# A change to a kernel

A Trainium2 kernel in raw Bass. Each change is traced through the code before it is run; then its result is given, and at the end why.

## The inputs

From the reference program:

~~~python
D_MODEL = 1024
BATCH = 1
SEQ = 512
DEPTH = 2
N_MIXERS = 3
N_HEADS = 8
HEAD_DIM = 128
WIDTH = N_HEADS * HEAD_DIM
ROPE_THETA = 10000.0
NORM_EPS = 1e-6
Q_BLOCK = 128
MOBA_BLOCK = 256
MOBA_TOPK = 3
MOBA_Q_CHUNK = 8
DIFF_SUB_DIM = HEAD_DIM // 2
DIFF_LAMBDA_STD = 0.1
kernel_name = "hybrid_moba_fox_diffattn_gated"
_drawn_inputs = setup_inputs
def setup_inputs(seed: int = 0) -> dict:
    key = jax.random.key(seed)
    ks = jax.random.split(key, 20)
    na, nbl, nc = _layers_of(0), _layers_of(1), _layers_of(2)
    f32 = jnp.float32
    w_in_scale = D_MODEL ** -0.5
    w_out_scale = WIDTH ** -0.5
    def gain(k, shape):
        return 1.0 + 0.02 * jax.random.normal(k, shape, f32)
    return {
        "x": jax.random.normal(ks[0], (BATCH, SEQ, D_MODEL), f32),
        "norm_g": gain(ks[1], (DEPTH, D_MODEL)),
        "w_out": jax.random.normal(ks[2], (DEPTH, WIDTH, D_MODEL), f32) * w_out_scale,
        "a_w_in": jax.random.normal(ks[3], (na, D_MODEL, 4 * WIDTH), f32) * w_in_scale,
        "a_q_norm": gain(ks[4], (na, HEAD_DIM)),
        "a_k_norm": gain(ks[5], (na, HEAD_DIM)),
        "b_w_in": jax.random.normal(ks[6], (nbl, D_MODEL, 4 * WIDTH + N_HEADS), f32) * w_in_scale,
        "b_f_bias": jax.random.uniform(ks[7], (nbl, N_HEADS), f32, minval=1.0, maxval=4.0),
        "b_q_norm": gain(ks[8], (nbl, HEAD_DIM)),
        "b_k_norm": gain(ks[9], (nbl, HEAD_DIM)),
        "c_w_in": jax.random.normal(ks[10], (nc, D_MODEL, 4 * WIDTH), f32) * w_in_scale,
        "c_q_norm": gain(ks[11], (nc, DIFF_SUB_DIM)),
        "c_k_norm": gain(ks[12], (nc, DIFF_SUB_DIM)),
        "c_lambda_q1": DIFF_LAMBDA_STD * jax.random.normal(ks[13], (nc, DIFF_SUB_DIM), f32),
        "c_lambda_k1": DIFF_LAMBDA_STD * jax.random.normal(ks[14], (nc, DIFF_SUB_DIM), f32),
        "c_lambda_q2": DIFF_LAMBDA_STD * jax.random.normal(ks[15], (nc, DIFF_SUB_DIM), f32),
        "c_lambda_k2": DIFF_LAMBDA_STD * jax.random.normal(ks[16], (nc, DIFF_SUB_DIM), f32),
        "c_subln": gain(ks[17], (nc, HEAD_DIM)),
    }
def setup_inputs(seed=0):
    import zlib
    import numpy as np
    out = dict(_drawn_inputs(seed))
    spreads = {}
    factors = {'norm_g': 5.593, 'a_q_norm': 8.0, 'a_k_norm': 8.0, 'b_q_norm': 8.0, 'b_k_norm': 8.0}
    for name, (base, spread) in spreads.items():
        noise = np.random.default_rng([zlib.crc32(name.encode()), seed]).standard_normal(out[name].shape)
        drawn = base * np.exp(spread * noise) if base else spread * noise
        out[name] = __import__('jax').numpy.asarray(drawn.astype(out[name].dtype))
    for name, factor in factors.items():
        out[name] = (out[name] * factor).astype(out[name].dtype)
    return out
~~~

## The kernel

This version passes the check below. Parts that the changes do not touch are left out, as marked.

~~~python
from contextlib import ExitStack
import concourse.bass as bass
import concourse.mybir as mybir
P = 128
SEQ = 512
DM = 1024
HEADS = 8
LAYERS = 2
TILES = SEQ // P
KC = DM // P
CH = 4 * P
OUT_CHUNKS = DM // CH
JOBS = HEADS + OUT_CHUNKS
WARM_UPS = 19
RAW = 4
EPS = 1e-6
SCALE = float(P) ** -0.5
MASKED = -3.0e38
TRI = sum(P * (t + 1) for t in range(TILES))
F32 = mybir.dt.float32
F32R = mybir.dt.float32r
BF16 = mybir.dt.bfloat16
ALU = mybir.AluOpType
ACT = mybir.ActivationFunctionType
AX = mybir.AxisListType
S_AT = {3: (3, 0), 2: (4, 0), 1: (5, 0), 0: (5, 256)}
T_ORDER = (3, 2, 1, 0)
PT_AT = {0: (3, 0), 1: (4, 0), 2: (5, 0), 3: (5, 256)}
P_COL = {t: sum(P * (u + 1) for u in range(t)) for t in range(TILES)}
PT_COL = {j: sum(SEQ - P * i for i in range(j)) for j in range(TILES)}
PT_GROUPS = ((0,), (1,), (2, 3))
def build_trunk(nc, x, norm_g, w_out, a_w_in, a_q_norm, a_k_norm, b_w_in, b_f_bias, b_q_norm,
                b_k_norm, rope_cos, rope_sin, out):
    with ExitStack() as ctx:
        def sb(name, shape, dt=F32):
            return ctx.enter_context(nc.sbuf_tensor(name, shape, dt))
        def sem(name):
            return ctx.enter_context(nc.semaphore(name))
        xs = sb("xs", [P, TILES, DM])
        hT_hi = sb("hT_hi", [P, KC, SEQ], F32R)
        hT_lo = sb("hT_lo", [P, KC, SEQ], F32R)
        w_raw = sb("w_raw", [P, RAW, CH])
        w_hi = sb("w_hi", [P, 2, KC, CH], F32R)
        w_lo = sb("w_lo", [P, 2, KC, CH], F32R)
        with nc.sbuf_tensor("first_raw", [P, KC, CH], F32) as first_raw, \
             nc.sbuf_tensor("wf_raw", [P, KC, HEADS], F32) as wf_raw, \
             nc.sbuf_tensor("gains", [P, 2, P], F32) as gains, \
             nc.sbuf_tensor("xn_2", [P, DM], F32) as xn_2:
            pass
        yT_hi = sb("yT_hi", [P, HEADS, SEQ], F32R)
# ... lines 51 to 53 left out
        v_hi = sb("v_hi", [P, 2, TILES, P], F32R)
        v_lo = sb("v_lo", [P, 2, TILES, P], F32R)
# ... lines 56 to 61 left out
        cos_t = sb("cos_t", [P, TILES, 2, P])
        sin_t = sb("sin_t", [P, TILES, 2, P])
        crows = sb("crows", [P, SEQ], F32R)
        pick = sb("pick", [P, 2, P], F32R)
        ident = sb("ident", [P, P])
        mask = sb("mask", [P, P])
        junk = sb("junk", [P, 4, P], BF16)
        onehot = sb("onehot", [P, HEADS])
        wf_hi = sb("wf_hi", [P, KC, HEADS], F32R)
        wf_lo = sb("wf_lo", [P, KC, HEADS], F32R)
        fbias = sb("fbias", [P, HEADS])
        flog = sb("flog", [P, 4, TILES, HEADS])
        ssx = sb("ssx", [P, TILES, 2])
        msx = sb("msx", [P, TILES])
        ssq = sb("ssq", [P, 2, 2])
        msq = sb("msq", [P, 2, 2])
# ... lines 78 to 83 left out
        banks = ctx.enter_context(nc.psum_tensor("banks", [P, 8, SEQ], F32))
        Z_BANK, QT_BANK, Y_BANK = 2, 6, 7
        LOGF_BANK, CUM_BANK = 3, 4
# ... lines 87 to 98 left out
        whi_set = sem("whi_set")
# ... lines 100 to 108 left out
        a_done = sem("a_done")
        ssq_set = sem("ssq_set")
        vhi_set = sem("vhi_set")
# ... lines 112 to 132 left out
        z_done = sem("z_done")
        ez_set = sem("ez_set")
        ez1_set = sem("ez1_set")
        gate_set = sem("gate_set")
        o_done = sem("o_done")
        x_added = sem("x_added")
        f_done = sem("f_done")
        f_step = sem("f_step")
        f_act = sem("f_act")
        cum_done = sem("cum_done")
        wf_split = sem("wf_split")
        chi_set = sem("chi_set")
        c_set = sem("c_set")
        pick_set = sem("pick_set")
        block = ctx.enter_context(nc.Block())
        def wait(eng, s, n):
            if not isinstance(n, int) or n > 0:
                eng.wait_ge(s, n)
        def f32(ap):
            return ap.bitcast(F32)
        def bcast(ap, n):
            return ap.unsqueeze(1).broadcast_to([ap.shape[0], n, ap.shape[1]])
        def unit_bank(c, t):
            return QT_BANK if c == 0 and t == 3 else t
        out_parts = [(unit_bank(c, t), t, slice(c * CH, (c + 1) * CH)) for c in range(OUT_CHUNKS) for t in range(TILES)]
        bank, t, cols = out_parts.pop()
        out_parts += [(bank, t, slice(cols.start, cols.start + CH // 2)),
                      (QT_BANK, t, slice(cols.start + CH // 2, cols.stop))]
        def normed(layer, t):
            if layer == 0 and t == 2:
                return xn_2[:, :]
            if t == 0 or (layer == 1 and t % 2 == 0):
                return qkn[:, :, :, :].rearrange("p a b n -> p (a b n)")
            return probs[:, 0:DM]
        def heads_loop(eng, layer, first, period, last):
            first(layer)
            period(layer, 0, 0)
            with eng.Fori(0, HEADS // 2 - 1) as i:
                for s in range(2):
                    period(layer, 2 * i + 1 + s, 1 - s)
            last(layer)
        @block.sync
        def _(sp):
            w_in = (a_w_in, b_w_in)
            def load_job(layer, h, src_of):
                j = JOBS * layer + h
                for k in range(KC):
                    if not isinstance(j, int) or j > 1 or k >= RAW:
                        sp.wait_ge(wlo_set, KC * j + k - RAW + 1)
                    load_chunk(w_raw[:, k % RAW, :], src_of(k), raw_in[k % RAW])
            def load_chunk(dst, src, loaded):
                if len(src.shape) == 3:
                    dst = dst.rearrange("p (g n) -> p g n", n=P)
                sp.dma_start(dst, src).then_inc(loaded, 16)
            def load_first(ks):
                for k in ks:
                    load_chunk(first_raw[:, k, :], head_src(0, 0)(k), first_in[k])
            def head_src(layer, h):
                def src(k):
                    rows = w_in[layer][0, k * P:(k + 1) * P, 0:4 * DM].rearrange("p (g n) -> p g n", g=4)
                    return rows[:, :, bass.ds(h * P, P)]
                return src
            def out_src(layer, c):
                return lambda k: w_out[layer, k * P:(k + 1) * P, c * CH:(c + 1) * CH]
            def load_x(t):
                sp.dma_start(xs[:, t, :], x[0, t * P:(t + 1) * P, :]).then_inc(x_in[t], 16)
            def load_tables():
                for m in range(2):
                    sp.dma_start(gains[:, m, :], (a_q_norm, a_k_norm)[m][0].partition_broadcast(P)).then_inc(tables_in, 16)
                sp.dma_start(cos_t[:, :, 1, :], rope_cos.rearrange("(t p) n -> p t n", p=P)).then_inc(tables_in, 16)
                sp.dma_start(sin_t[:, :, 1, :], rope_sin.rearrange("(t p) n -> p t n", p=P)).then_inc(tables_in, 16)
            def load_forget():
                sp.dma_start(wf_raw[:, :, :], b_w_in[0, :, 4 * DM:].rearrange("(k p) n -> p k n", p=P)).then_inc(small_in, 16)
                sp.dma_start(fbias[:, :], b_f_bias[0].partition_broadcast(P)).then_inc(small_in, 16)
# ... lines 207 to 229 left out
            for n, (_, t, cols) in enumerate(out_parts):
                sp.wait_ge(x_added, TILES * OUT_CHUNKS * (LAYERS - 1) + n + 1)
                sp.dma_start(out[0, t * P:(t + 1) * P, cols], xs[:, t, cols]).then_inc(out_saved, 16)
            sp.wait_ge(out_saved, 16 * len(out_parts))
        @block.tensor
        def _(pe):
            def three(dst, pairs, first, last):
                n = len(pairs)
                for m, ((ah, al), (bh, bl)) in enumerate(pairs):
                    pe.matmul(dst, ah, bh, start=first and m == 0, stop=False)
                    pe.matmul(dst, ah, bl, start=False, stop=False)
                    mm = pe.matmul(dst, al, bh, start=False, stop=last and m == n - 1)
                return mm
            def warm_up():
                for _ in range(WARM_UPS):
                    pe.transpose(banks[:, Y_BANK, 0:P], ident[:, :], ident[:, :])
            def turn_hidden(layer, t):
                n = TILES * layer + t
                buf = normed(layer, t)
                for half in range(2):
                    pe.wait_ge(xn_set, 2 * n + half + 1)
                    wait(pe, hTlo_set, 2 * (n - 1) + half + 1)
                    for k in range(4):
                        c = half * 4 + k
                        mm = pe.transpose(banks[:, QT_BANK + half, k * P:(k + 1) * P],
                                          buf[:, c * P:(c + 1) * P], ident[:, :])
                    mm.then_inc(hT_turned, 1)
            def qkv(layer, h, slot, t, halfway=None):
                a = TILES * (HEADS * layer + h) + t
                first_tile = isinstance(a, int) and a == 0
                if t == 0 and not first_tile:
                    wait(pe, wlo_set, KC * (JOBS * layer + h + 1))
                wait(pe, vlo_set, a - 1)
                for k in range(KC):
                    if k == KC // 2 and halfway:
                        halfway()
                    if isinstance(h, int) and h == 0 and k % 4 == 0:
                        pe.wait_ge(hTlo_set, 2 * (TILES * layer + t) + k // 4 + 1)
                    if first_tile:
                        pe.wait_ge(wlo_odd if k % 2 else wlo_set, k // 2 + 1 if k % 2 else k + 2)
                    mm = three(banks[:, t % 2, 0:3 * P],
                               [((hT_hi[:, k, t * P:(t + 1) * P], hT_lo[:, k, t * P:(t + 1) * P]),
                                 (w_hi[:, slot, k, 0:3 * P], w_lo[:, slot, k, 0:3 * P]))], k == 0, k == KC - 1)
                mm.then_inc(a_done, 1)
            def zproj(layer, h, slot):
                g = HEADS * layer + h
                wait(pe, gate_set, g)
                mm = three(banks[:, Z_BANK, :],
                           [((w_hi[:, slot, k, 3 * P:], w_lo[:, slot, k, 3 * P:]),
                             (hT_hi[:, k, :], hT_lo[:, k, :])) for k in range(KC)], True, True)
                mm.then_inc(z_done, 1)
            def turn_qk(layer, h):
                g = HEADS * layer + h
                pe.wait_ge(qkn_set, TILES * (g + 1))
                wait(pe, qkTlo_set, 2 * g)
                wait(pe, y_gated, g)
                for m in range(2):
                    for t in range(TILES):
                        mm = pe.transpose(banks[:, QT_BANK + m, t * P:(t + 1) * P], qkn[:, t, m, :], ident[:, :])
                    mm.then_inc(qk_turned, 1)
            def scores(layer, h, s):
                g = HEADS * layer + h
                pe.wait_ge(qkTlo_set, 2 * (g + 1))
                wait(pe, pTlo_set, 3 * g)
                if layer == 1:
                    pe.wait_ge(c_set, 1)
                    pe.wait_ge(pick_set, h + 1)
                for t in T_ORDER:
# ... lines 298 to 308 left out
                    if t != 1:
                        mm.then_inc(s_done, 1)
            def turn_probs(layer, h):
                g = HEADS * layer + h
                pe.wait_ge(probs_set, TILES * (g + 1))
                for js in PT_GROUPS:
                    for j in js:
                        bank, col = PT_AT[j]
                        for t in range(j, TILES):
                            mm = pe.transpose(banks[:, bank, col + (t - j) * P:col + (t - j + 1) * P],
                                              probs[:, P_COL[t] + j * P:P_COL[t] + (j + 1) * P], ident[:, :])
                    mm.then_inc(p_turned, 1)
            def values(layer, h, s):
                g = HEADS * layer + h
                pe.wait_ge(pTlo_set, 3 * (g + 1))
                pe.wait_ge(vlo_set, TILES * (g + 1))
                wait(pe, qkTlo_set, 2 * (g + 1))
                parts = ((v_hi, pT_hi), (v_hi, pT_lo), (v_lo, pT_hi))
                work = [(0, *parts[0]), *((j, *ab) for j in range(1, TILES) for ab in parts),
                        (0, *parts[1]), (0, *parts[2])]
                for n, (j, a, b) in enumerate(work):
                    w = SEQ - j * P
                    mm = pe.matmul(banks[:, Y_BANK, j * P:SEQ], a[:, s, j, :], b[:, PT_COL[j]:PT_COL[j] + w],
                                   start=n == 0, stop=n == len(work) - 1)
                mm.then_inc(y_done, 1)
            def project(layer, c, t, ks, first, last):
                mm = three(banks[:, unit_bank(c, t), :],
                           [((yT_hi[:, k, t * P:(t + 1) * P], yT_lo[:, k, t * P:(t + 1) * P]),
                             (w_hi[:, c, k, :], w_lo[:, c, k, :])) for k in ks], first, last)
                if last:
                    mm.then_inc(o_done, 1)
            def project_part(bank, t, cols):
                w = slice(cols.start - CH, cols.stop - CH)
                mm = three(banks[:, bank, 0:w.stop - w.start],
                           [((yT_hi[:, k, t * P:(t + 1) * P], yT_lo[:, k, t * P:(t + 1) * P]),
                             (w_hi[:, 1, k, w], w_lo[:, 1, k, w])) for k in range(HEADS)], True, True)
                mm.then_inc(o_done, 1)
            def logf():
                pe.wait_ge(wf_split, 2)
                for t in range(TILES):
                    mm = three(banks[:, LOGF_BANK, t * HEADS:(t + 1) * HEADS],
                               [((hT_hi[:, k, t * P:(t + 1) * P], hT_lo[:, k, t * P:(t + 1) * P]),
                                 (wf_hi[:, k, :], wf_lo[:, k, :])) for k in range(KC)], True, True)
                mm.then_inc(f_done, 1)
            def cumulate():
                pe.wait_ge(f_step, 4)
                pe.wait_ge(tri_set, 2)
                for t in range(TILES):
                    mm = pe.matmul(banks[0:HEADS, CUM_BANK, t * P:SEQ], flog[:, 3, t, :],
                                   sin_t[:, :, :, :].rearrange("p a b n -> p (a b n)")[:, 0:SEQ - t * P],
                                   start=t == 0, stop=t == TILES - 1)
                mm.then_inc(cum_done, 1)
            def first(layer):
                if layer == 0:
# ... lines 363 to 366 left out
                        qkv(layer, 0, 0, t, (lambda: turn_hidden(layer, t + 1)) if t + 1 < TILES else None)
                else:
                    qkv(layer, 0, 0, 0)
                    turn_hidden(layer, TILES - 1)
                    for t in range(1, TILES):
                        qkv(layer, 0, 0, t)
                if layer == 1:
                    logf()
                zproj(layer, 0, 0)
                if layer == 1:
                    cumulate()
                turn_qk(layer, 0)
            def period(layer, h, s):
                qkv(layer, h + 1, 1 - s, 0)
                scores(layer, h, s)
                qkv(layer, h + 1, 1 - s, 1)
                qkv(layer, h + 1, 1 - s, 2)
                turn_probs(layer, h)
                qkv(layer, h + 1, 1 - s, 3)
                values(layer, h, s)
                zproj(layer, h + 1, 1 - s)
                turn_qk(layer, h + 1)
            def last(layer):
                g = HEADS * (layer + 1)
                u = TILES * OUT_CHUNKS * layer
                h = HEADS - 1
                pe.wait_ge(wlo_set, KC * (JOBS * layer + HEADS + 1))
                pe.wait_ge(ylo_set, g - 1)
                pe.wait_ge(vlo_set, TILES * g)
# ... lines 396 to 406 left out
                for t in range(TILES):
                    project(layer, 0, t, [h], False, True)
                pe.wait_ge(wlo_set, KC * (JOBS * layer + HEADS + 2))
                for t in range(TILES):
                    pe.wait_ge(x_added, u + 1 + t)
# ... lines 412 to 421 left out
        def _(act):
            def split_w(layer, h, slot, ks):
                j = JOBS * layer + h
                for k in ks:
                    if k == 0:
                        if isinstance(h, int) and h < 2:
                            wait(act, o_done, TILES * (OUT_CHUNKS * (layer - 1) + h + 1))
                        else:
                            wait(act, z_done, HEADS * layer + h - 1)
                    raw = w_raw[:, k % RAW, :]
                    if isinstance(j, int) and j == 0:
                        raw = first_raw[:, k, :]
                        act.wait_ge(first_in[k], 16)
                    else:
                        act.wait_ge(raw_in[k % RAW], 16 * (2 * (j - 1) + k // RAW + 1))
                    act.activation(w_hi[:, slot, k, :], raw, ACT.Copy).then_inc(whi_set, 1)
            def square_x(layer, t):
                n = TILES * layer + t
                if layer == 0:
                    act.wait_ge(x_in[t], 16)
                else:
                    act.wait_ge(x_added, TILES * OUT_CHUNKS * layer - TILES + t + 1)
                act.activation(hT_hi[:, :, t * P:(t + 1) * P], xs[:, t, :].rearrange("p (k n) -> p k n", k=KC),
                               ACT.Square, scale=DM ** -0.5, accum_out=ssx[:, t, 0:1]).then_inc(xsq_set, 1)
            def split_hidden(layer, t):
                n = TILES * layer + t
                for half in range(2):
                    act.wait_ge(hT_turned, 2 * n + half + 1)
                    act.activation(hT_hi[:, 4 * half:4 * half + 4, t * P:(t + 1) * P],
                                   banks[:, QT_BANK + half, :].rearrange("p (k n) -> p k n", k=4),
                                   ACT.Copy).then_inc(hThi_set, 1)
            def read_qkv(layer, h, s, t):
                a = TILES * (HEADS * layer + h) + t
                act.wait_ge(a_done, a + 1)
                wait(act, rstd_set, a - 1)
                wait(act, ssq_set, a - 1)
                for m in range(2):
                    sq = act.activation(junk[:, 2 * (t % 2) + m, :], banks[:, t % 2, m * P:(m + 1) * P],
                                        ACT.Square, scale=SCALE, accum_out=ssq[:, t % 2, m:m + 1])
                sq.then_inc(ssq_set, 1)
                act.activation(v_hi[:, s, t, :], banks[:, t % 2, 2 * P:3 * P], ACT.Copy).then_inc(vhi_set, 1)
            def split_qk(layer, h):
                g = HEADS * layer + h
                for m in range(2):
                    act.wait_ge(qk_turned, 2 * g + m + 1)
                    act.activation(qkT_hi[:, m, :], banks[:, QT_BANK + m, :], ACT.Copy).then_inc(qkThi_set, 1)
            def exps(layer, h):
                g = HEADS * layer + h
                wait(act, p_turned, 3 * g)
                for n, t in enumerate(T_ORDER):
                    bank, col = S_AT[t]
                    w = P * (t + 1)
                    act.wait_ge(max_set, TILES * g + (n + 1 if n < 2 else TILES))
                    act.activation(probs[:, P_COL[t]:P_COL[t] + w], banks[:, bank, col:col + w], ACT.Exp,
                                   bias=negmax[:, t:t + 1], accum_out=rowsum[:, t:t + 1]).then_inc(exp_set, 1)
            def split_probs(layer, h):
                g = HEADS * layer + h
                for n, js in enumerate(PT_GROUPS):
                    w = sum(SEQ - j * P for j in js)
                    c = PT_COL[js[0]]
                    act.wait_ge(p_turned, 3 * g + n + 1)
                    act.activation(pT_hi[:, c:c + w], banks[:, PT_AT[js[0]][0], 0:w], ACT.Copy).then_inc(pThi_set, 1)
            def split_y(layer, h):
                g = HEADS * layer + h
                act.wait_ge(y_gated, g + 1)
                act.activation(yT_hi[:, bass.ds(h, 1), :].rearrange("p a n -> p (a n)"), gz[:, 1, :],
                               ACT.Copy).then_inc(yhi_set, 1)
            def exp_z(layer, h):
                g = HEADS * layer + h
                act.wait_ge(z_done, g + 1)
                wait(act, gate_set, g)
                act.activation(gz[:, 0, :], banks[:, Z_BANK, :], ACT.Exp, scale=-1.0).then_inc(ez_set, 1)
            def first(layer):
                if layer == 0:
# ... lines 496 to 503 left out
                    for t in range(TILES):
# ... lines 505 to 507 left out
                        if t + 2 < TILES:
                            split_hidden(layer, t + 2)
                        if t + 1 < TILES:
                            split_w(layer, 1, 1, (2 * t, 2 * t + 1))
                        else:
                            act.wait_ge(small_in, 32)
                            act.activation(wf_hi[:, :, :], wf_raw[:, :, :], ACT.Copy).then_inc(wf_split, 1)
                else:
                    read_qkv(layer, 0, 0, 0)
                    split_hidden(layer, TILES - 1)
                    for t in range(1, TILES):
                        split_w(layer, 1, 1, (2 * t - 2, 2 * t - 1))
                        read_qkv(layer, 0, 0, t)
                split_w(layer, 1, 1, (6, 7))
                if layer == 1:
                    act.wait_ge(f_step, 2)
                    act.activation(flog[:, 1, :, :], flog[:, 1, :, :], ACT.Exp, scale=-1.0).then_inc(f_act, 1)
                    act.wait_ge(f_step, 3)
                    act.activation(flog[:, 2, :, :], flog[:, 1, :, :], ACT.Ln).then_inc(f_act, 1)
                exp_z(layer, 0)
                if layer == 1:
                    act.wait_ge(cum_done, 1)
                    act.wait_ge(consts_set, 1)
                    act.activation(crows[0:HEADS, :], banks[0:HEADS, CUM_BANK, :], ACT.Copy,
                                   scale=-1.0).then_inc(chi_set, 1)
                split_qk(layer, 0)
            def period(layer, h, s):
# ... lines 535 to 545 left out
                exp_z(layer, h + 1)
            def last(layer):
                h = HEADS - 1
                exps(layer, h)
# ... lines 550 to 562 left out
        def _(dve):
            def norm_x(layer, t):
                n = TILES * layer + t
                buf = normed(layer, t)
                dve.wait_ge(xrs_set, n + 1)
                dve.wait_ge(gain_in[layer], 16)
                wait(dve, hT_turned, 2 * (n - 1) if layer or t == 3 else 0)
                for half in range(2):
                    cols = slice(half * DM // 2, (half + 1) * DM // 2)
                    dve.scalar_tensor_tensor(out=buf[:, cols], in0=xs[:, t, cols], scalar=ssx[:, t, 1:2],
                                             in1=gz[:, half, :], op0=ALU.mult, op1=ALU.mult).then_inc(xn_set, 1)
            def split_hidden(layer, t):
                n = TILES * layer + t
                for half in range(2):
                    dve.wait_ge(hThi_set, 2 * n + half + 1)
                    dst = slice(4 * half, 4 * half + 4), slice(t * P, (t + 1) * P)
                    dve.tensor_tensor(hT_lo[:, dst[0], dst[1]],
                                      banks[:, QT_BANK + half, :].rearrange("p (k n) -> p k n", k=4),
                                      f32(hT_hi[:, dst[0], dst[1]]), ALU.subtract).then_inc(hTlo_set, 1)
            def split_w_odd(ks):
                for k in ks:
                    dve.wait_ge(whi_set, k + 1)
                    dve.tensor_tensor(w_lo[:, 0, k, :], first_raw[:, k, :], f32(w_hi[:, 0, k, :]),
                                      ALU.subtract).then_inc(wlo_odd, 1)
            def rope_tables():
                dve.wait_ge(tables_in, 64)
                dve.tensor_scalar(gains[:, 0, :], gains[:, 0, :], SCALE, None, ALU.mult).then_inc(tables_set, 1)
                dve.wait_ge(tables_set, 1)
                half = P // 2
                for m in range(2):
                    for a in range(2):
                        last = dve.tensor_tensor(sin_t[:, :, m, a * half:(a + 1) * half],
                                                 sin_t[:, :, 1, a * half:(a + 1) * half],
                                                 bcast(gains[:, m, (1 - a) * half:(2 - a) * half], TILES), ALU.mult)
                last.then_inc(tables_set, 1)
            def rot_steps(layer, h, t):
                return 3 * (TILES * h + t) if layer == 0 else 3 * TILES * HEADS + TILES * h + t
            def read_qkv(layer, h, s, t):
                a = TILES * (HEADS * layer + h) + t
                qk = banks[:, t % 2, 0:2 * P].rearrange("p (m n) -> p m n", m=2)
                r = rot_steps(layer, h, t)
                dve.wait_ge(vhi_set, a + 1)
                wait(dve, qkn_set, a)
                if layer == 0:
                    dve.tensor_tensor(rot[:, 0], qk, cos_t[:, t], ALU.mult).then_inc(rot_set, 1)
                    swapped = banks[:, t % 2, 0:2 * P].rearrange("p (m a n) -> p m a n", m=2, a=2)[:, :, ::-1, :]
                    dve.tensor_tensor(rot[:, 1].rearrange("p m (a n) -> p m a n", a=2), swapped,
                                      sin_t[:, t].rearrange("p m (a n) -> p m a n", a=2), ALU.mult).then_inc(rot_set, 1)
                else:
                    dve.tensor_tensor(rot[:, 0], qk, cos_t[:, 0], ALU.mult).then_inc(rot_set, 1)
                dve.tensor_tensor(v_lo[:, s, t, :], banks[:, t % 2, 2 * P:3 * P], f32(v_hi[:, s, t, :]),
                                  ALU.subtract).then_inc(vlo_set, 1)
                if layer == 0:
                    dve.wait_ge(rot_set, r + 2)
                    dve.tensor_tensor(rot[:, 0], rot[:, 0], rot[:, 1], ALU.add).then_inc(rot_set, 1)
            def norm_qk(layer, h, t):
                a = TILES * (HEADS * layer + h) + t
                dve.wait_ge(rot_set, rot_steps(layer, h, t) + (3 if layer == 0 else 1))
                dve.wait_ge(rstd_set, a + 1)
                for m in range(2):
                    last = dve.tensor_scalar(qkn[:, t, m, :], rot[:, 0, m, :], rstd[:, t % 2, m:m + 1], None, ALU.mult)
                last.then_inc(qkn_set, 1)
            def split_qk(layer, h):
                g = HEADS * layer + h
                for m in range(2):
                    dve.wait_ge(qkThi_set, 2 * g + m + 1)
                    dve.tensor_tensor(qkT_lo[:, m, :], banks[:, QT_BANK + m, :], f32(qkT_hi[:, m, :]),
                                      ALU.subtract).then_inc(qkTlo_set, 1)
            def maxima(layer, h):
                g = HEADS * layer + h
                def mask_tile(n):
                    t = T_ORDER[n]
                    bank, col = S_AT[t]
                    block_at = banks[:, bank, col + P * t:col + P * (t + 1)]
                    dve.wait_ge(s_done, 3 * g + min(n, 2) + 1)
                    dve.tensor_tensor(block_at, block_at, mask[:, :], ALU.add).then_inc(mask_added, 1)
                wait(dve, exp_set, TILES * g)
                mask_tile(0)
                for n, t in enumerate(T_ORDER):
# ... lines 642 to 647 left out
            def normalise(layer, h):
                g = HEADS * layer + h
                for n, t in enumerate(T_ORDER):
                    dve.wait_ge(exp_set, TILES * g + n + 1)
                    dve.reciprocal(rinv[:, t:t + 1], rowsum[:, t:t + 1]).then_inc(rinv_set, 1)
                for n, t in enumerate(T_ORDER):
                    p = probs[:, P_COL[t]:P_COL[t] + P * (t + 1)]
                    dve.wait_ge(rinv_set, TILES * g + n + 1)
                    dve.tensor_scalar(p, p, rinv[:, t:t + 1], None, ALU.mult).then_inc(probs_set, 1)
            def split_probs(layer, h):
                g = HEADS * layer + h
                for n, js in enumerate(PT_GROUPS):
                    w = sum(SEQ - j * P for j in js)
                    c = PT_COL[js[0]]
                    dve.wait_ge(pThi_set, 3 * g + n + 1)
                    dve.tensor_tensor(pT_lo[:, c:c + w], banks[:, PT_AT[js[0]][0], 0:w], f32(pT_hi[:, c:c + w]),
                                      ALU.subtract).then_inc(pTlo_set, 1)
            def gate_y(layer, h):
                g = HEADS * layer + h
                dve.wait_ge(y_done, g + 1)
                dve.wait_ge(gate_set, g + 1)
                dve.tensor_tensor(gz[:, 1, :], banks[:, Y_BANK, :], gz[:, 1, :], ALU.mult).then_inc(y_gated, 1)
                dve.wait_ge(yhi_set, g + 1)
                row = bass.ds(h, 1)
                dve.tensor_tensor(yT_lo[:, row, :].rearrange("p a n -> p (a n)"), gz[:, 1, :],
                                  f32(yT_hi[:, row, :].rearrange("p a n -> p (a n)")),
                                  ALU.subtract).then_inc(ylo_set, 1)
            def silu(layer, h):
                g = HEADS * layer + h
                dve.wait_ge(ez_set, g + 1)
                dve.tensor_scalar(gz[:, 0, :], gz[:, 0, :], 1.0, None, ALU.add).then_inc(ez1_set, 1)
            def silu_part(layer, h, n):
                g = HEADS * layer + h
                part = gz[:, 0, n * P:(n + 1) * P]
                if n == 0:
                    dve.wait_ge(ez1_set, 5 * g + 1)
                dve.reciprocal(part, part).then_inc(ez1_set, 1)
                if n == 3:
                    dve.wait_ge(ez1_set, 5 * g + 5)
                    wait(dve, ylo_set, g)
                    dve.tensor_tensor(gz[:, 1, :], banks[:, Z_BANK, :], gz[:, 0, :], ALU.mult).then_inc(gate_set, 1)
            def set_pick(h, s):
                wait(dve, s_done, 3 * (HEADS + h - 1))
                dve.tensor_scalar(pick[:, s, :], ident[:, :], 0.0, onehot[:, bass.ds(h, 1)],
                                  ALU.mult, ALU.add).then_inc(pick_set, 1)
            def add_unit(layer, u):
                c, t = divmod(u, TILES)
                n = TILES * OUT_CHUNKS * layer + u
                dve.wait_ge(o_done, n + 1)
                part = xs[:, t, c * CH:(c + 1) * CH]
                dve.tensor_tensor(part, banks[:, unit_bank(c, t), :], part, ALU.add).then_inc(x_added, 1)
            def add_part(n, bank, t, cols):
                dve.wait_ge(o_done, TILES * OUT_CHUNKS * (LAYERS - 1) + n + 1)
                dve.tensor_tensor(xs[:, t, cols], banks[:, bank, 0:cols.stop - cols.start], xs[:, t, cols],
                                  ALU.add).then_inc(x_added, 1)
            def log_sigmoid():
                f, e, ln, lf = (flog[:, n] for n in range(4))
                dve.wait_ge(f_done, 1)
                dve.tensor_tensor(f, banks[:, LOGF_BANK, 0:TILES * HEADS].rearrange("p (t h) -> p t h", t=TILES),
                                  bcast(fbias[:, :], TILES), ALU.add).then_inc(f_step, 1)
                dve.wait_ge(f_step, 1)
                dve.scalar_tensor_tensor(out=e, in0=f, scalar=-1.0, in1=f, op0=ALU.mult,
                                         op1=ALU.max).then_inc(f_step, 1)
                dve.wait_ge(f_act, 1)
                dve.tensor_scalar(e, e, 1.0, None, ALU.add).then_inc(f_step, 1)
                dve.wait_ge(f_act, 2)
                dve.scalar_tensor_tensor(out=lf, in0=f, scalar=0.0, in1=ln, op0=ALU.min,
                                         op1=ALU.subtract).then_inc(f_step, 1)
            def first(layer):
                if layer == 0:
# ... lines 718 to 732 left out
                    norm_qk(layer, 0, 1)
                    split_hidden(layer, 3)
                    for t in range(2, TILES):
                        read_qkv(layer, 0, 0, t)
                        norm_qk(layer, 0, t)
                    dve.wait_ge(wf_split, 1)
                    dve.tensor_tensor(wf_lo[:, :, :], wf_raw[:, :, :], f32(wf_hi[:, :, :]),
                                      ALU.subtract).then_inc(wf_split, 1)
                else:
                    dve.wait_ge(qk_gain_in, 32)
                    dve.tensor_scalar(cos_t[:, 0, 0, :], cos_t[:, 0, 0, :], SCALE, None, ALU.mult).then_inc(tables_set, 1)
                    dve.wait_ge(tables_set, 4)
                    read_qkv(layer, 0, 0, 0)
                    norm_qk(layer, 0, 0)
                    split_hidden(layer, TILES - 1)
                    for t in range(1, TILES):
                        read_qkv(layer, 0, 0, t)
                        norm_qk(layer, 0, t)
                    log_sigmoid()
                    dve.wait_ge(consts_set, 1)
                    set_pick(0, 0)
                if layer == 1:
                    dve.wait_ge(chi_set, 1)
# ... lines 756 to 759 left out
            def period(layer, h, s):
# ... lines 761 to 779 left out
                split_qk(layer, h + 1)
            def last(layer):
                h = HEADS - 1
                silu(layer, h)
# ... lines 784 to 804 left out
        def _(pool):
            def split_w(layer, h, slot, ks, by=1):
                j = JOBS * layer + h
                for k in ks:
                    wait(pool, whi_set, KC * j + k + 1)
                    raw = first_raw[:, k, :] if isinstance(j, int) and j == 0 else w_raw[:, k % RAW, :]
                    pool.tensor_tensor(w_lo[:, slot, k, :], raw, f32(w_hi[:, slot, k, :]),
                                       ALU.subtract).then_inc(wlo_set, by)
            def rstd_x(layer, t):
                n = TILES * layer + t
                pool.wait_ge(xsq_set, n + 1)
                pool.tensor_tensor(msx[:, t:t + 1], ssx[:, t, 0:1], eps[:, 0:1], ALU.add).then_inc(xms_set, 1)
                pool.wait_ge(xms_set, n + 1)
                pool.tensor_tensor(ssx[:, t, 1:2], msx[:, t:t + 1], power[:, 0:1],
                                   ALU.pow).then_inc(xrs_set, 1)
            def rstd_qk(layer, h, t):
                a = TILES * (HEADS * layer + h) + t
                pool.wait_ge(ssq_set, a + 1)
                wait(pool, qkn_set, a - 1)
                pool.tensor_tensor(msq[:, t % 2, :], ssq[:, t % 2, :], eps[:, :], ALU.add).then_inc(msq_set, 1)
                pool.wait_ge(msq_set, a + 1)
                pool.tensor_tensor(rstd[:, t % 2, :], msq[:, t % 2, :], power[:, :], ALU.pow).then_inc(rstd_set, 1)
# ... lines 827 to 868 left out
            def period(layer, h, s):
                rstd_qk(layer, h + 1, 0)
                split_w(layer, h + 2, s, (0, 1, 2, 3))
                rstd_qk(layer, h + 1, 1)
                split_w(layer, h + 2, s, (4,))
                rstd_qk(layer, h + 1, 2)
                split_w(layer, h + 2, s, (5, 6, 7))
                rstd_qk(layer, h + 1, 3)
            def last(layer):
                split_w(layer, HEADS + 1, 1, range(KC))
                if layer + 1 < LAYERS:
                    for t in range(TILES):
                        split_w(layer + 1, 0, 0, (2 * t, 2 * t + 1))
                        rstd_x(layer + 1, t)
            for layer in range(LAYERS):
                heads_loop(pool, layer, first, period, last)
_INS = ["x", "norm_g", "w_out", "a_w_in", "a_q_norm", "a_k_norm", "b_w_in", "b_f_bias", "b_q_norm", "b_k_norm"]
_OUT = ((1, SEQ, DM), "float32")
def rope_constants():
    import numpy as np
    half = P // 2
    inv = 1.0 / np.float32(10000.0) ** (np.arange(0, P, 2, dtype=np.float32) / np.float32(P))
    ang = np.arange(SEQ, dtype=np.float32)[:, None] * inv.astype(np.float32)[None, :]
    cos, sin = np.cos(ang).astype(np.float32), np.sin(ang).astype(np.float32)
    assert cos.shape == (SEQ, half)
    return np.concatenate([cos, cos], 1), np.concatenate([-sin, sin], 1)
def kernel(**inputs):
# ... lines 896 to 902 left out
    for name, a in given.items():
        arrays[f"in_{name}_dram"] = a
        args.append(nc.dram_tensor(f"in_{name}_dram", a.shape, mybir.dt.from_np(a.dtype), kind="ExternalInput").ap())
    shape, dtype = _OUT
    args.append(nc.dram_tensor("out_0_dram", shape, mybir.dt.from_np(np.dtype(dtype)), kind="ExternalOutput").ap())
# ... lines 908 to 911 left out
~~~

## The check

Each version is built for the chip and then run in the instruction-level simulator with its race detector on. The run must end, and the outputs must be finite and agree with the reference within bounds. A version can fail by a data race, a semaphore race, a deadlock, NaN or inf, wrong values, a read of memory that it has not written, or a refusal by the build. The simulator fills memory that was never written with NaN and refuses most reads of bytes that still belong to an earlier tile.

## Change 1, to the kernel above

~~~diff
--- before.py
+++ after.py
@@ -9,6 +9,9 @@
 TILES = SEQ // P
 KC = DM // P
 CH = 4 * P
+QKV = HEADS
+Z_AT = HEADS + 3 * P
+WIDE = HEADS + CH
 OUT_CHUNKS = DM // CH
 JOBS = HEADS + OUT_CHUNKS
 WARM_UPS = 19
@@ -40,8 +43,8 @@
         hT_hi = sb("hT_hi", [P, KC, SEQ], F32R)
         hT_lo = sb("hT_lo", [P, KC, SEQ], F32R)
         w_raw = sb("w_raw", [P, RAW, CH])
-        w_hi = sb("w_hi", [P, 2, KC, CH], F32R)
-        w_lo = sb("w_lo", [P, 2, KC, CH], F32R)
+        w_hi = sb("w_hi", [P, 2, KC, WIDE], F32R)
+        w_lo = sb("w_lo", [P, 2, KC, WIDE], F32R)
         with nc.sbuf_tensor("first_raw", [P, KC, CH], F32) as first_raw, \
              nc.sbuf_tensor("wf_raw", [P, KC, HEADS], F32) as wf_raw, \
              nc.sbuf_tensor("gains", [P, 2, P], F32) as gains, \
@@ -65,10 +68,8 @@
         pick = sb("pick", [P, 2, P], F32R)
         ident = sb("ident", [P, P])
         mask = sb("mask", [P, P])
-        junk = sb("junk", [P, 4, P], BF16)
+        junk = sb("junk", [P, 2, P], BF16)
         onehot = sb("onehot", [P, HEADS])
-        wf_hi = sb("wf_hi", [P, KC, HEADS], F32R)
-        wf_lo = sb("wf_lo", [P, KC, HEADS], F32R)
         fbias = sb("fbias", [P, HEADS])
         flog = sb("flog", [P, 4, TILES, HEADS])
         ssx = sb("ssx", [P, TILES, 2])
@@ -136,7 +137,7 @@
         gate_set = sem("gate_set")
         o_done = sem("o_done")
         x_added = sem("x_added")
-        f_done = sem("f_done")
+        f_read = sem("f_read")
         f_step = sem("f_step")
         f_act = sem("f_act")
         cum_done = sem("cum_done")
@@ -158,6 +159,8 @@
         bank, t, cols = out_parts.pop()
         out_parts += [(bank, t, slice(cols.start, cols.start + CH // 2)),
                       (QT_BANK, t, slice(cols.start + CH // 2, cols.stop))]
+        def with_forget(layer, h):
+            return layer == 1 and isinstance(h, int) and h == 0
         def normed(layer, t):
             if layer == 0 and t == 2:
                 return xn_2[:, :]
@@ -260,6 +263,11 @@
                 if t == 0 and not first_tile:
                     wait(pe, wlo_set, KC * (JOBS * layer + h + 1))
                 wait(pe, vlo_set, a - 1)
+                w0 = QKV
+                if with_forget(layer, h):
+                    pe.wait_ge(wf_split, 2)
+                    wait(pe, f_read, t - 1)
+                    w0 = 0
                 for k in range(KC):
                     if k == KC // 2 and halfway:
                         halfway()
@@ -267,15 +275,15 @@
                         pe.wait_ge(hTlo_set, 2 * (TILES * layer + t) + k // 4 + 1)
                     if first_tile:
                         pe.wait_ge(wlo_odd if k % 2 else wlo_set, k // 2 + 1 if k % 2 else k + 2)
-                    mm = three(banks[:, t % 2, 0:3 * P],
+                    mm = three(banks[:, t % 2, w0:Z_AT],
                                [((hT_hi[:, k, t * P:(t + 1) * P], hT_lo[:, k, t * P:(t + 1) * P]),
-                                 (w_hi[:, slot, k, 0:3 * P], w_lo[:, slot, k, 0:3 * P]))], k == 0, k == KC - 1)
+                                 (w_hi[:, slot, k, w0:Z_AT], w_lo[:, slot, k, w0:Z_AT]))], k == 0, k == KC - 1)
                 mm.then_inc(a_done, 1)
             def zproj(layer, h, slot):
                 g = HEADS * layer + h
                 wait(pe, gate_set, g)
                 mm = three(banks[:, Z_BANK, :],
-                           [((w_hi[:, slot, k, 3 * P:], w_lo[:, slot, k, 3 * P:]),
+                           [((w_hi[:, slot, k, Z_AT:], w_lo[:, slot, k, Z_AT:]),
                              (hT_hi[:, k, :], hT_lo[:, k, :])) for k in range(KC)], True, True)
                 mm.then_inc(z_done, 1)
             def turn_qk(layer, h):
@@ -334,24 +342,18 @@
             def project(layer, c, t, ks, first, last):
                 mm = three(banks[:, unit_bank(c, t), :],
                            [((yT_hi[:, k, t * P:(t + 1) * P], yT_lo[:, k, t * P:(t + 1) * P]),
-                             (w_hi[:, c, k, :], w_lo[:, c, k, :])) for k in ks], first, last)
+                             (w_hi[:, c, k, QKV:], w_lo[:, c, k, QKV:])) for k in ks], first, last)
                 if last:
                     mm.then_inc(o_done, 1)
             def project_part(bank, t, cols):
-                w = slice(cols.start - CH, cols.stop - CH)
-                mm = three(banks[:, bank, 0:w.stop - w.start],
+                w = slice(QKV + cols.start - CH, QKV + cols.stop - CH)
+                width = cols.stop - cols.start
+                mm = three(banks[:, bank, 0:width],
                            [((yT_hi[:, k, t * P:(t + 1) * P], yT_lo[:, k, t * P:(t + 1) * P]),
                              (w_hi[:, 1, k, w], w_lo[:, 1, k, w])) for k in range(HEADS)], True, True)
                 mm.then_inc(o_done, 1)
-            def logf():
-                pe.wait_ge(wf_split, 2)
-                for t in range(TILES):
-                    mm = three(banks[:, LOGF_BANK, t * HEADS:(t + 1) * HEADS],
-                               [((hT_hi[:, k, t * P:(t + 1) * P], hT_lo[:, k, t * P:(t + 1) * P]),
-                                 (wf_hi[:, k, :], wf_lo[:, k, :])) for k in range(KC)], True, True)
-                mm.then_inc(f_done, 1)
             def cumulate():
-                pe.wait_ge(f_step, 4)
+                pe.wait_ge(f_step, 3)
                 pe.wait_ge(tri_set, 2)
                 for t in range(TILES):
                     mm = pe.matmul(banks[0:HEADS, CUM_BANK, t * P:SEQ], flog[:, 3, t, :],
@@ -370,8 +372,6 @@
                     turn_hidden(layer, TILES - 1)
                     for t in range(1, TILES):
                         qkv(layer, 0, 0, t)
-                if layer == 1:
-                    logf()
                 zproj(layer, 0, 0)
                 if layer == 1:
                     cumulate()
@@ -434,7 +434,7 @@
                         act.wait_ge(first_in[k], 16)
                     else:
                         act.wait_ge(raw_in[k % RAW], 16 * (2 * (j - 1) + k // RAW + 1))
-                    act.activation(w_hi[:, slot, k, :], raw, ACT.Copy).then_inc(whi_set, 1)
+                    act.activation(w_hi[:, slot, k, QKV:], raw, ACT.Copy).then_inc(whi_set, 1)
             def square_x(layer, t):
                 n = TILES * layer + t
                 if layer == 0:
@@ -454,12 +454,12 @@
                 a = TILES * (HEADS * layer + h) + t
                 act.wait_ge(a_done, a + 1)
                 wait(act, rstd_set, a - 1)
-                wait(act, ssq_set, a - 1)
+                wait(act, ssq_set, a)
                 for m in range(2):
-                    sq = act.activation(junk[:, 2 * (t % 2) + m, :], banks[:, t % 2, m * P:(m + 1) * P],
+                    sq = act.activation(junk[:, m, :], banks[:, t % 2, QKV + m * P:QKV + (m + 1) * P],
                                         ACT.Square, scale=SCALE, accum_out=ssq[:, t % 2, m:m + 1])
                 sq.then_inc(ssq_set, 1)
-                act.activation(v_hi[:, s, t, :], banks[:, t % 2, 2 * P:3 * P], ACT.Copy).then_inc(vhi_set, 1)
+                act.activation(v_hi[:, s, t, :], banks[:, t % 2, QKV + 2 * P:Z_AT], ACT.Copy).then_inc(vhi_set, 1)
             def split_qk(layer, h):
                 g = HEADS * layer + h
                 for m in range(2):
@@ -511,7 +511,7 @@
                             split_w(layer, 1, 1, (2 * t, 2 * t + 1))
                         else:
                             act.wait_ge(small_in, 32)
-                            act.activation(wf_hi[:, :, :], wf_raw[:, :, :], ACT.Copy).then_inc(wf_split, 1)
+                            act.activation(w_hi[:, 0, :, 0:HEADS], wf_raw[:, :, :], ACT.Copy).then_inc(wf_split, 1)
                 else:
                     read_qkv(layer, 0, 0, 0)
                     split_hidden(layer, TILES - 1)
@@ -520,9 +520,9 @@
                         read_qkv(layer, 0, 0, t)
                 split_w(layer, 1, 1, (6, 7))
                 if layer == 1:
+                    act.wait_ge(f_step, 1)
+                    act.activation(flog[:, 1, :, :], flog[:, 1, :, :], ACT.Exp, scale=-1.0).then_inc(f_act, 1)
                     act.wait_ge(f_step, 2)
-                    act.activation(flog[:, 1, :, :], flog[:, 1, :, :], ACT.Exp, scale=-1.0).then_inc(f_act, 1)
-                    act.wait_ge(f_step, 3)
                     act.activation(flog[:, 2, :, :], flog[:, 1, :, :], ACT.Ln).then_inc(f_act, 1)
                 exp_z(layer, 0)
                 if layer == 1:
@@ -582,7 +582,7 @@
             def split_w_odd(ks):
                 for k in ks:
                     dve.wait_ge(whi_set, k + 1)
-                    dve.tensor_tensor(w_lo[:, 0, k, :], first_raw[:, k, :], f32(w_hi[:, 0, k, :]),
+                    dve.tensor_tensor(w_lo[:, 0, k, QKV:], first_raw[:, k, :], f32(w_hi[:, 0, k, QKV:]),
                                       ALU.subtract).then_inc(wlo_odd, 1)
             def rope_tables():
                 dve.wait_ge(tables_in, 64)
@@ -599,18 +599,18 @@
                 return 3 * (TILES * h + t) if layer == 0 else 3 * TILES * HEADS + TILES * h + t
             def read_qkv(layer, h, s, t):
                 a = TILES * (HEADS * layer + h) + t
-                qk = banks[:, t % 2, 0:2 * P].rearrange("p (m n) -> p m n", m=2)
+                qk = banks[:, t % 2, QKV:QKV + 2 * P].rearrange("p (m n) -> p m n", m=2)
                 r = rot_steps(layer, h, t)
                 dve.wait_ge(vhi_set, a + 1)
                 wait(dve, qkn_set, a)
                 if layer == 0:
                     dve.tensor_tensor(rot[:, 0], qk, cos_t[:, t], ALU.mult).then_inc(rot_set, 1)
-                    swapped = banks[:, t % 2, 0:2 * P].rearrange("p (m a n) -> p m a n", m=2, a=2)[:, :, ::-1, :]
+                    swapped = banks[:, t % 2, QKV:QKV + 2 * P].rearrange("p (m a n) -> p m a n", m=2, a=2)[:, :, ::-1, :]
                     dve.tensor_tensor(rot[:, 1].rearrange("p m (a n) -> p m a n", a=2), swapped,
                                       sin_t[:, t].rearrange("p m (a n) -> p m a n", a=2), ALU.mult).then_inc(rot_set, 1)
                 else:
                     dve.tensor_tensor(rot[:, 0], qk, cos_t[:, 0], ALU.mult).then_inc(rot_set, 1)
-                dve.tensor_tensor(v_lo[:, s, t, :], banks[:, t % 2, 2 * P:3 * P], f32(v_hi[:, s, t, :]),
+                dve.tensor_tensor(v_lo[:, s, t, :], banks[:, t % 2, QKV + 2 * P:Z_AT], f32(v_hi[:, s, t, :]),
                                   ALU.subtract).then_inc(vlo_set, 1)
                 if layer == 0:
                     dve.wait_ge(rot_set, r + 2)
@@ -700,12 +700,12 @@
                 dve.wait_ge(o_done, TILES * OUT_CHUNKS * (LAYERS - 1) + n + 1)
                 dve.tensor_tensor(xs[:, t, cols], banks[:, bank, 0:cols.stop - cols.start], xs[:, t, cols],
                                   ALU.add).then_inc(x_added, 1)
+            def read_forget(t):
+                dve.wait_ge(a_done, TILES * HEADS + t + 1)
+                dve.tensor_tensor(flog[:, 0, t, :], banks[:, t % 2, 0:HEADS], fbias[:, :], ALU.add).then_inc(f_read, 1)
             def log_sigmoid():
                 f, e, ln, lf = (flog[:, n] for n in range(4))
-                dve.wait_ge(f_done, 1)
-                dve.tensor_tensor(f, banks[:, LOGF_BANK, 0:TILES * HEADS].rearrange("p (t h) -> p t h", t=TILES),
-                                  bcast(fbias[:, :], TILES), ALU.add).then_inc(f_step, 1)
-                dve.wait_ge(f_step, 1)
+                dve.wait_ge(f_read, TILES)
                 dve.scalar_tensor_tensor(out=e, in0=f, scalar=-1.0, in1=f, op0=ALU.mult,
                                          op1=ALU.max).then_inc(f_step, 1)
                 dve.wait_ge(f_act, 1)
@@ -736,16 +736,18 @@
                         read_qkv(layer, 0, 0, t)
                         norm_qk(layer, 0, t)
                     dve.wait_ge(wf_split, 1)
-                    dve.tensor_tensor(wf_lo[:, :, :], wf_raw[:, :, :], f32(wf_hi[:, :, :]),
+                    dve.tensor_tensor(w_lo[:, 0, :, 0:HEADS], wf_raw[:, :, :], f32(w_hi[:, 0, :, 0:HEADS]),
                                       ALU.subtract).then_inc(wf_split, 1)
                 else:
                     dve.wait_ge(qk_gain_in, 32)
                     dve.tensor_scalar(cos_t[:, 0, 0, :], cos_t[:, 0, 0, :], SCALE, None, ALU.mult).then_inc(tables_set, 1)
                     dve.wait_ge(tables_set, 4)
+                    read_forget(0)
                     read_qkv(layer, 0, 0, 0)
                     norm_qk(layer, 0, 0)
                     split_hidden(layer, TILES - 1)
                     for t in range(1, TILES):
+                        read_forget(t)
                         read_qkv(layer, 0, 0, t)
                         norm_qk(layer, 0, t)
                     log_sigmoid()
@@ -808,7 +810,7 @@
                 for k in ks:
                     wait(pool, whi_set, KC * j + k + 1)
                     raw = first_raw[:, k, :] if isinstance(j, int) and j == 0 else w_raw[:, k % RAW, :]
-                    pool.tensor_tensor(w_lo[:, slot, k, :], raw, f32(w_hi[:, slot, k, :]),
+                    pool.tensor_tensor(w_lo[:, slot, k, QKV:], raw, f32(w_hi[:, slot, k, QKV:]),
                                        ALU.subtract).then_inc(wlo_set, by)
             def rstd_x(layer, t):
                 n = TILES * layer + t
~~~

### Trace

1. The diff, in order.
 - Constants `QKV=8`, `Z_AT=392`, `WIDE=520`.
 - `w_hi`/`w_lo` rows go from 512 to 520; `junk` is halved; `wf_hi`/`wf_lo` are removed.
 - Semaphore `f_done` becomes `f_read`; `with_forget` is added.
 - PE `qkv`: new waits on `wf_split` and `f_read`, operands `w0:Z_AT`, output in bank `t % 2`.
 - PE `zproj`, `project`, `project_part`: columns shifted by 8. `logf` is removed; `cumulate` waits `f_step` 3.
 - ACT: `split_w` writes from column 8; `read_qkv` shifted, with `ssq_set` wait `a` and `junk[:, m]`; the forget split writes `w_hi[:, 0, :, 0:HEADS]`; `f_step` waits 1 and 2.
 - DVE: `split_w_odd` and `read_qkv` shifted; `read_forget(t)` added; `log_sigmoid` starts from `f_read`; forget `w_lo` written.
 - Pool: `split_w` shifted.

2. Space. `w_hi` and `w_lo` each grow by 2*8*8*4 = 512 bytes per partition, together 1024. `wf_hi` and `wf_lo` gave 8*8*4 = 256 each, together 512. `junk` falls from 4*128*2 = 1024 to 512. The net growth is 1024 - 512 - 512 = 0 bytes.

3. Widths. Does each operand match? `split_w` writes `QKV:`, 520-8 = 512 columns, from a 512-wide raw. `zproj` takes 392:520, 128 columns. `project` takes 8:520, 512 columns, one full bank. `project_part` for cols 512:768 gives w = 8:264 and for 768:1024 gives 264:520, each 256 wide. `qkv` is 384 wide from 8, or 392 wide from 0, within the 512 fp32 of a bank. The q, k and v reads start at 8, 136 and 264, matching the weights at 8. All agree.

4. Who writes `w_hi[:, 0, :, 0:8]` before layer 1 reads it? ACT writes it in layer 0 at t = 3 after `small_in` 32, with `wf_split` 1; DVE writes the `w_lo` part after `wf_split` 1, giving 2. PE does `pe.wait_ge(wf_split, 2)`. Could a later split overwrite it? Both engines' splits and `split_w_odd` touch only columns 8 and up, so slot 0 keeps the forget weights through layer 0. Layer 1 head 0 is called as `qkv(layer, 0, 0, t)`, slot 0. The other printed matmuls read from column 8 up. Sound.

5. When does `with_forget` hold? Layer 1 with h the Python int 0, so only in `first(1)`. `period` calls `qkv` with h+1, which is 1 or more or a register expression. The four calls t = 0..3 match four `read_forget` calls.

6. Renumbered steps. `f_step` now reaches 1 after e, 2 after e+1, 3 after lf. ACT waits 1 before Exp (`f_act` 1) and 2 before Ln (`f_act` 2); DVE waits `f_act` 1 and 2 between; PE waits 3. `fbias` is covered, because DVE passed `wf_split` 1, which follows ACT's `small_in` 32. `dve.wait_ge(f_read, TILES)` wants 4, and t = 0..3 supplies 4. The chain ends and does not cycle.

7. Removed block `logf`: it took away its write of bank 3 and its `wf_split` wait, the latter now in `qkv`. `cumulate` writes bank 4, whose printed earlier uses belong to the scores and probability transposes of layer 0, well before. No gap follows from the removal.

8. `junk` with half the slots: tile a writes `junk[:, 0]` and `junk[:, 1]`, as tile a-1 did. ACT now waits `ssq_set >= a`; for a = 1 that is tile 0's second square complete, and for a = 32 it is tile 31's. The first square of a tile precedes the second in a strict FIFO queue. The awaited increment comes from an earlier instruction, so no deadlock arises.

9. Can PE overwrite forget columns before they are read? Tile t = 2 writes bank 0 and waits `f_read >= 1`, which is tile 0; t = 3 waits 2, tile 1. For head 1, t = 0, a = 36 and the wait is `vlo_set >= 35`, i.e. tile 2 of head 0, whose subtraction follows `read_forget(2)` in DVE's order. For t = 1 the wait is 36, tile 3. These rewrites are covered.

10. Readers of one bank on two engines. `read_forget(0)` on DVE: `dve.wait_ge(a_done, TILES * HEADS + t + 1)`, i.e. `a_done >= 33`, then it reads `banks[:, 0, 0:8]`. ACT `read_qkv(1, 0, 0, 0)`, a = 32: `a_done >= 33`, `rstd_set >= 31`, `ssq_set >= 32`, then two squares over bank 0 columns 8:264 and a copy of 264:392. Does anything place one before the other? ACT has no wait on `f_read`. DVE's next wait on ACT, `dve.wait_ge(vhi_set, a + 1)` = 33, stands in `read_qkv`, after `read_forget`. DVE's preceding `qk_gain_in` and `tables_set` waits concern tables, not this tile's reads.

11. Is a disjoint-column pair of reads harmless? The Trainium skill's PSUM page states that two different engines on the same bank and 32-partition quadrant collide, ScalarE read against VectorE read included, even at disjoint columns. Both accesses cover all 128 partitions of bank 0, and the same `a_done` increment releases both. ACT's other waits for older tiles are likely already met.

12. Other trips. t = 1: DVE waits 34 and reads bank 1; ACT waits `a_done` 34, `rstd_set` 32 and `ssq_set` 33, then reads bank 1. t = 3: DVE waits 36, ACT waits 36, bank 1 again. DVE has finished the previous tile by then, but that orders nothing between the two readers of the new tile. The old `logf` read had bank 3 to itself, and every printed q/k/v read on DVE comes behind `vhi_set`.

13. Weighing. Layout, values, steps and space hold up. The unordered ACT and DVE accesses to bank `t % 2` have no closing line on any of the four tiles, and the shared release makes overlap probable as well as possible. The forecast is a PSUM bank conflict reported by the race detector. The remaining doubt is whether the detector counts two reads.

Verdict before the run: it fails with a data race (chance of passing: 10 in 100).

### Result

The version failed with a data race.

~~~text
PsumBankConflict: PSUM bank conflict (core 0): DVE READ(banks) and the earlier Activation READ(banks) both use PSUM bank 0, partitions 0-31, and nothing orders them: the earlier instruction is Activation instruction #298 and engine DVE is only synchronized with Activation instructions through #295.
Prior Instruction I-2887 : ACT Activation out=[dt.float32r@v_hi_set:[[1024, 128], [1, 128]]] in=[dt.float32@banks_set+264:[[4096, 128], [1, 128]], 0, 1, 0] func=ActivationFunctionType.Copy  update:S[vhi_set]++1
Current Instruction I-3944 : DVE TensorTensor wait:S[a_done]>=33 out=[dt.float32@flog_set:[[128, 128], [1, 8]]] in=[dt.float32@banks_set:[[4096, 128], [1, 8]], dt.float32@fbias_set:[[8, 128], [1, 8]]] op=AluOpType.add  update:S[f_read]++1
~~~

## Trying a fix

Steps 10 and 11 found it: DVE's `read_forget(0)`, released by `a_done` >= 33, reads bank 0 unordered with Activation #298, the `v_hi` copy at column 264. A repair must put the read behind that copy; `vhi_set` counts it, one per tile.

~~~diff
--- before.py
+++ after.py
@@ -702,5 +702,5 @@
                                   ALU.add).then_inc(x_added, 1)
             def read_forget(t):
-                dve.wait_ge(a_done, TILES * HEADS + t + 1)
+                dve.wait_ge(vhi_set, TILES * HEADS + t + 1)
                 dve.tensor_tensor(flog[:, 0, t, :], banks[:, t % 2, 0:HEADS], fbias[:, :], ALU.add).then_inc(f_read, 1)
             def log_sigmoid():
~~~

`vhi_set` reaches 33 to 36 after ACT's last read of each tile, so all four forget reads follow both squares and the copy. ACT never waits on `f_read`, and PE's waits for it concern earlier tiles, so no cycle arises; `read_qkv` needed the same count next anyway. Counts and space stay unchanged. The remaining risk is a second conflict that this early stop hid, perhaps in a left-out line. Chance of passing: 90 in 100.

The patched version passed the check.

The run confirms that the wait on `vhi_set` clears the reported conflict, and no second fault showed in the simulator; the patched version was not run on a chip. The patch cures the fault and keeps the whole change. It gives up only the possible overlap of the forget read with ACT's reads of the same tile, and the missing order that allowed this overlap was the fault. The try says that a repair must put the read behind the copy, which is too strong: a wait of ACT on `f_read` ahead of the tile's squares would order the same accesses the other way round; that form was not run. The printed lines show no other place to mend.

## Why change 1 failed

Two engines that access one PSUM bank and 32-partition quadrant need an order between them, even when both only read and their columns are disjoint. The rule comes from the message and from the Trainium skill's PSUM page alike. Before the change, the forget product went to bank 3, away from banks 0 and 1 where ACT reads q, k and v, and DVE's q, k and v reads stood behind ACT's copy.

A chip would be harmed too when the reads overlap: that page gives error 1004 and mostly wrong data for colliding readers. This kernel was not run on a chip.

The trace in hindsight. Steps 10 to 12 decided it, and they hold. The first run settles the doubt of step 13: the detector does count two reads. Recounted: growth 1024 - 512 - 512 = 0 bytes; `ssq_set` >= 32 at a = 32; `vlo_set` >= 35 at a = 36; `f_read` >= 1 and 2 at t = 2 and 3. Step 7's view of bank 4 covers printed lines only. The patched version keeps the shifted layout, the shared `junk` and the `f_read` waits, and its pass supports steps 2 to 9 in the simulator.

To carry over. When a change makes a new access share a PSUM bank and 32-partition quadrant with an access on another engine, check that waits order the two with each other; for two readers, both waiting for the producer is not enough, even on disjoint columns.
